# A change to a kernel

A Trainium2 kernel in raw Bass. Each change is traced through the code before it is run; then its result is given, and at the end why.

## The inputs

From the reference program:

~~~python
D_MODEL = 1024
BATCH = 1
SEQ = 512
DEPTH = 2
A_HEAD_DIM = 64
A_Q_HEADS = 8
A_KV_HEADS = 2
WINDOW = 128
ROPE_THETA = 10000.0
B_HEADS = 4
B_HEAD_DIM = 128
B_CONV = 4
B_CHUNK = 64
LRU_WIDTH = D_MODEL
LRU_BLOCKS = 4
LRU_CONV = 4
LRU_C = 8.0
D_FF = 4 * D_MODEL
A_Q_W = A_Q_HEADS * A_HEAD_DIM
A_KV_W = A_KV_HEADS * A_HEAD_DIM
B_W = B_HEADS * B_HEAD_DIM
HYB_SPLITS = (A_Q_W, A_KV_W, A_KV_W, 3 * B_W, B_W, B_HEADS, B_HEADS)
HYB_PROJ = A_Q_W + 2 * A_KV_W + 4 * B_W + 2 * B_HEADS
MIX_W = A_Q_W + B_W
N_HYB = (DEPTH + 1) // 2
N_REC = DEPTH // 2
DN_ALPHA = (2 * DEPTH) ** 0.25
DN_BETA = (8 * DEPTH) ** -0.25
LN_EPS = 1e-5
NORM_EPS = 1e-6
HEAD_DIM = 64
A_GROUPS = ((128, 1), (512, 4), (2048, 16))
A_HEADS_PER_GROUP = 4
A_HEADS = A_HEADS_PER_GROUP * len(A_GROUPS)
A_WIDTH = A_HEADS * HEAD_DIM
B_HEADS_2 = D_MODEL // HEAD_DIM
B_WIDTH = B_HEADS_2 * HEAD_DIM
N_A = DEPTH // 2
N_B = DEPTH - N_A
D_FF_2 = 2816
CONV_W = 3
ROPE_DIM = HEAD_DIM // 4
BLK = 128
def setup_inputs(seed=0):
    out = dict(first_inputs(seed))
    for name, value in second_inputs(seed + 1).items():
        if name != "x":
            out[name + "_2"] = value
    return out
def setup_inputs(seed=0):
    import zlib
    import numpy as np
    out = dict(_drawn_inputs(seed))
    spreads = {}
    factors = {'hyb_sinks': 26.336,
     'hyb_a_log': 3.104,
     'hyb_norm_w': 23.337,
     'rec_b_a': 51.386,
     'rec_b_x': 8.0,
     'conv_b_2': 4.932}
    for name, (base, spread) in spreads.items():
        noise = np.random.default_rng([zlib.crc32(name.encode()), seed]).standard_normal(out[name].shape)
        drawn = base * np.exp(spread * noise) if base else spread * noise
        out[name] = __import__('jax').numpy.asarray(drawn.astype(out[name].dtype))
    for name, factor in factors.items():
        out[name] = (out[name] * factor).astype(out[name].dtype)
    return out
~~~

## The kernel

This version passes the check below. Parts that the changes do not touch are left out, as marked.

~~~python
import numpy as np
import concourse.bass as bass
from concourse import mybir
from contextlib import ExitStack
F = mybir.dt.float32
R = mybir.dt.float32r
B16 = mybir.dt.bfloat16
ACT = mybir.ActivationFunctionType
ALU = mybir.AluOpType
AXX = mybir.AxisListType.X
T = 512
ALPHA = 4 ** 0.25
NW, AHEAD = 7, 4
VEC_SIZES = [
    ("ln1g", 16), ("ln1b", 16), ("ln2g", 16), ("ln2b", 16), ("ng", 64), ("kvn", 8),
    ("hcw", 48), ("hnw", 1), ("sink", 8), ("alog", 1), ("dtb", 1),
# ... lines 17 to 19 left out
VEC_AT = {}
_n = 0
for _name, _k in VEC_SIZES:
    VEC_AT[_name] = _n
# ... lines 24 to 30 stand in the diff
    for name, k in parts:
        out[name] = (at, k)
        at += k
    return out, at
# ... lines 35 to 39 left out
def plan_units():
    plan = [("hyb", i, 8) for i in range(23)] + [("hwo", i, 8) for i in range(8)]
# ... lines 42 to 66 left out
class Signal:
    def __init__(self, sem):
        self.sem, self.n, self.value = sem, 0, {}
    def at(self, key, by=1):
        self.n += by
        self.value[key] = self.n
        return self.sem, by
    def at_all(self, keys):
        self.n += len(keys)
        for key in keys:
            self.value[key] = self.n
        return self.sem, len(keys)
class Lane:
    def __init__(self, e):
        self.e, self.met = e, {}
    def wait_ge(self, signal, key):
        if self.e is COUNT:
            return
        value = signal.value[key]
        if self.met.get(signal, 0) < value:
            self.met[signal] = value
            self.e.wait_ge(signal.sem, value)
class Count:
    def then_inc(self, sem, by):
        return self
# ... lines 92 to 97 left out
def build_program(nc, D):
    with ExitStack() as ctx:
        def sb(name, shape, dt=F):
            return ctx.enter_context(nc.sbuf_tensor(name, shape, dt))
        signals = []
        def signal(name):
            signals.append(Signal(ctx.enter_context(nc.semaphore("s_" + name))))
            return signals[-1]
        WH = sb("WH", [128, NW, 1024], R)
        with nc.sbuf_tensor("WL", [128, NW, 1024], R) as WL:
            pass
        RAW = sb("RAW", [128, NW, 1024])
        X = sb("X", [128, 8, T])
        with nc.sbuf_tensor("XH", [128, 8, T], R) as XH, nc.sbuf_tensor("XL", [128, 8, T], R) as XL:
# ... lines 112 to 114 left out
        TM = sb("TM", [128, 8, T])
        VEC = sb("VEC", [128, NVEC])
        CST = sb("CST", [128, len(SMALL) * 128])
        COL = sb("COL", [128, 256])
        identb = sb("IDB", [128, 128], B16)[:, :]
        causal = sb("CSL", [128, 128], B16)[:, :]
        with nc.sbuf_tensor("H", [128, 32, T], R) as H:
            pass
        AR = sb("AR", [128, 32, T])
        PS = [ctx.enter_context(nc.psum_tensor(f"ps{i}", [128, T], F)) for i in range(8)]
        cst = {n: CST[:, 128 * i:128 * i + 128] for i, n in enumerate(SMALL)}
        ident, ones, onesd = cst["ident"], cst["ones"], cst["onesd"]
# ... lines 127 to 133 left out
        def vec(name, i=0, n=1, lo=0, hi=128):
            a = VEC_AT[name] + i
            return VEC[lo:hi, a:a + n]
        def c_of(base, at, name, lo=0, hi=128):
            a, k = at[name]
            return base[lo:hi, a:a + k]
        def c0(name, lo=0, hi=128):
            return c_of(Yf, at0, name, lo, hi)
        def c2(name, lo=0, hi=128):
            return c_of(ARf[:, 18 * T:], at2, name, lo, hi)
        def f32(ap):
            return ap.bitcast(F)
# ... lines 146 to 154 left out
        for u, (name, at, kb) in enumerate(PLAN):
# ... lines 156 to 184 left out
        def claim(pe, b):
            for taken, key in pe.until.pop(b, []):
                pe.wait_ge(taken, key)
# ... lines 188 to 245 left out
        x_hi, x_lo, x_mix, x_norm = signal("x_hi"), signal("x_lo"), signal("x_mix"), signal("x_norm")
# ... lines 247 to 254 left out
        at_s, at_mx, at_m, at_x, at_r, at_n = [signal("at_" + n) for n in ("s", "mx", "m", "x", "r", "n")]
        at_t, at_e, at_o, at_out = [signal("at_" + n) for n in ("t", "e", "o", "out")]
# ... lines 257 to 454 left out
                        dve.e.tensor_tensor(X[:, i, h], X[:, i, h], t, ALU.add).then_inc(*x_mix.at((("add", n), i, v)))
# ... lines 456 to 461 left out
                    pool.e.tensor_tensor(X[:, i, h], X[:, i, h], TM[:, 3 + i % 3, h], ALU.add).then_inc(*ln_p.at((n, "add", i, v)))
# ... lines 463 to 528 left out
        def norm_pool(pool, n, then=None):
# ... lines 530 to 605 left out
        def softplus_dve(dve, own, out, x, tmp):
# ... lines 607 to 621 left out
            dve.e.tensor_tensor(d, d, w, ALU.add).then_inc(*gate_dve.at((own, "d1")))
            yield
            dve.wait_ge(gate_dve, (own, "d1"))
            dve.e.reciprocal(d, d).then_inc(*gate_dve.at((own, "1/d")))
# ... lines 626 to 633 left out
            dve.e.scalar_tensor_tensor(out, x, 0.0, l, ALU.max, ALU.add).then_inc(*gate_dve.at((own, "out")))
# ... lines 635 to 638 left out
        def rope_rot_pe(pe, key, dst, rot, b=6):
# ... lines 640 to 642 left out
            pe.until[b] = [(rp_sin, key)]
        def rope_act(act, key, u, b, dst, scale, view=lambda bank: bank):
            act.wait_ge(unit_done, u)
            act.e.activation(dst, view(PS[b][:, :]), ACT.Copy, scale=scale).then_inc(*rp_in.at(key))
        def rope_pool(pool, key, dst, cos):
            pool.wait_ge(rp_rot, key)
            pool.e.tensor_tensor(dst, dst, cos, ALU.mult).then_inc(*rp_cos.at(key))
        def rope_dve(dve, key, dst, sin, tmp):
            dve.wait_ge(rp_rot, key)
            dve.e.tensor_tensor(tmp, PS[6][:, :], sin, ALU.mult).then_inc(*rp_sin.at(key))
# ... lines 653 to 758 stand in the diff
        def mix_out_pe(pe, name, n, nk, ahead=None):
            us, banks = UNIT[name], OUT_BANKS[name]
            run(ahead or beside(pe, us[:3], banks, XHS[:nk], XLS[:nk], ready_of(name, nk)))
            for i in range(4):
                if i == 3:
                    unit(pe, us[3], banks[3], XHS[:nk], XLS[:nk], ready_of(name, nk))
                pe.until[banks[i]] = [mixed((name,))(i, None)]
            last_four_pe(pe, us, XHS[:nk], XLS[:nk], ready_of(name, nk), mixed((name,)), lambda: stats_pe(pe, n, 0, True))
        def mix_take_dve(dve, name, x_was):
            us, banks = UNIT[name], OUT_BANKS[name]
            def take(m, v):
# ... lines 770 to 772 left out
                dve.e.scalar_tensor_tensor(X[:, m, c], X[:, m, c], ALPHA, PS[b][:, c], ALU.mult, ALU.add).then_inc(*x_mix.at(((name,), *earlier(m, v))))
# ... lines 774 to 900 left out
        def ffn_act(act, l, n):
# ... lines 902 to 911 left out
            for what, q in FFN_PARTS:
                if what == "up":
                    for m in range(PARTS[q]):
                        for s in range(2):
# ... lines 916 to 921 left out
                            act.e.activation(pair[s], TM[:, 6 + s, :], ACT.Identity, bias=vec("fcb", 44 * l + blk),
                                             scale=vec("fcw", 132 * l + 3 * blk + 2)).then_inc(*f_a.at((l, q, m, s)))
# ... lines 924 to 1074 left out
        QKV, Z, QA = [sl(i) for i in range(12)], [sl(12 + i) for i in range(4)], [sl(16 + i) for i in range(4)]
        KA, VA, GR, BR = sl(20), sl(21), sl(22), sl(23)
# ... lines 1077 to 1079 left out
        slide = c0("cos").bitcast(B16)[:, 0:256]
# ... lines 1081 to 1194 left out
        def hybrid_in_dve(dve):
# ... lines 1196 to 1218 left out
            def finish(m):
                dve.wait_ge(nm_rs, m)
                if m < 4:
                    dve.e.scalar_tensor_tensor(QKV[m], QKV[m], 128 ** -0.5, TM[:, 4 + m % 2, :], ALU.mult, ALU.mult).then_inc(*nm_out.at(m))
                else:
                    dve.e.tensor_tensor(QKV[m], QKV[m], TM[:, 4 + m % 2, :], ALU.mult).then_inc(*nm_out.at(m))
# ... lines 1225 to 1236 left out
            dve.e.tensor_copy(COL[:, 32:48], PS[0][:, 0:16]).then_inc(*gate_dve.at("g columns"))
            dve.e.tensor_copy(COL[:, 48:64], PS[1][:, 0:16]).then_inc(*gate_dve.at("columns"))
            dve.wait_ge(gate_act, "columns")
            dve.wait_ge(gate_dve, "columns")
            dve.e.tensor_tensor(COL[:, 64:80], COL[:, 64:80], COL[:, 48:64], ALU.mult).then_inc(*gate_dve.at("beta*g columns"))
        def hybrid_in_pool(pool):
# ... lines 1243 to 1261 stand in the diff
        spare = [sl(24 + i) for i in range(8)] + [TM[:, 5, :], TM[:, 6, :], TM[:, 7, :], Y[:, 7, :]]
        def by4(t):
            return t.rearrange("p (c i) -> p c i", c=4)
        def each(m):
            return m[:, None, :].broadcast_to([128, 4, 128])
        def along(v, h):
            return v[:, :, h:h + 1].broadcast_to([128, 4, 128])
# ... lines 1269 to 1274 stand in the diff
        def delta_pe(pe, h):
            P, Q, K, V, a_, c_, d_, e_, f_ = delta_tiles(h)
            did, dve, act, pool = d_pe[h], d_dve[h], d_act[h], d_pool[h]
            def four(key, a, b):
                for gs in CH:
                    mm = pe.e.matmul(P[:, gs], a[:, gs], b[:, gs], start=True, stop=True)
                mm.then_inc(*did.at(key))
            def turn(key, a):
# ... lines 1283 to 1288 stand in the diff
            yield
            pe.wait_ge(act, "gl")
            pe.e.matmul(P, c0("sel", 0, 4)[:, 128 * h:128 * h + 128], BR[0:4, :], start=True, stop=True).then_inc(*did.at("b"))
            yield
            pe.wait_ge(dve, "kb")
            four("kq", K, Q)
            yield
            pe.wait_ge(dve, "qk")
            four("kk", K, a_)
            yield
            pe.wait_ge(dve, "at")
            turn("tk", K)
            yield
            pe.wait_ge(act, "kc")
# ... lines 1303 to 1327 stand in the diff
            for c, gs in enumerate(CH):
                so, sn, vn = delta_state(a_, c)
                pe.wait_ge(dve, ("oc", c - 1) if c else "nw")
                mm = pe.e.matmul(P[:, 0:128], f_[:, gs], V[:, gs], start=True, stop=c == 0)
                if c:
                    pe.wait_ge(dve, ("S", c - 1))
                    mm = pe.e.matmul(P[:, 0:128], c_[:, gs], so, start=False, stop=True)
# ... lines 1335 to 1347 left out
            pe.e.matmul(P, ones, a_, start=True, stop=True).then_inc(*did.at("n"))
            pe.until[h] = [(act, "ln")]
            yield
        def delta_act(act, h):
            P, Q, K, V, a_, c_, d_, e_, f_ = delta_tiles(h)
            pe, did, dve, pool = d_pe[h], d_act[h], d_dve[h], d_pool[h]
            gl, kt = COL[:, 80 + 4 * h:84 + 4 * h], COL[:, 100 + 4 * h:104 + 4 * h]
            act.wait_ge(dve, "d0")
            act.e.activation(c_, P, ACT.Exp).then_inc(*did.at("eg"))
            act.e.activation(gl, P[:, 127:T:128], ACT.Exp).then_inc(*did.at("gl"))
            act.e.activation(kt, kt, ACT.Exp).then_inc(*did.at("kt"))
            act.wait_ge(dve, "dm")
            act.e.activation(d_, d_, ACT.Exp).then_inc(*did.at("dc"))
            yield
            yield
            yield
            yield
            act.wait_ge(pe, "tk")
            act.e.activation(K, P, ACT.Copy).then_inc(*did.at("kc"))
# ... lines 1367 to 1375 stand in the diff
            yield
            act.wait_ge(pe, "n")
            act.e.activation(c_, P, ACT.Ln, bias=EPS6, scale=1.0 / 128).then_inc(*did.at("ln"))
            act.wait_ge(did, "ln")
            act.e.activation(c_, c_, ACT.Exp, scale=-0.5).then_inc(*did.at("rs"))
            yield
            act.wait_ge(pool, "y")
            act.e.activation(XH[:, 4 + h, :], e_, ACT.Copy).then_inc(*x_hi.at(("hwo", 4 + h)))
        def delta_dve(dve, h):
            P, Q, K, V, a_, c_, d_, e_, f_ = delta_tiles(h)
# ... lines 1386 to 1389 left out
            dve.e.tensor_tensor(by4(d_), by4(P), along(gcol, h), ALU.subtract).then_inc(*did.at("d0"))
# ... lines 1391 to 1394 left out
            dve.e.tensor_tensor(a_, K, P, ALU.mult).then_inc(*did.at("kb"))
# ... lines 1396 to 1398 left out
            dve.e.tensor_tensor(d_, P, d_, ALU.mult).then_inc(*did.at("qk"))
            yield
            dve.wait_ge(pe, "kk")
            dve.wait_ge(pool, "qg")
            dve.e.tensor_tensor(c_, P, e_, ALU.mult).then_inc(*did.at("at"))
            yield
# ... lines 1405 to 1431 stand in the diff
            yield
            for c, gs in enumerate(CH):
                so, sn, vn = delta_state(a_, c)
                dve.wait_ge(pe, ("u", c))
                dve.e.tensor_copy(vn, P[:, 0:128]).then_inc(*did.at(("v", c)))
                yield
                dve.wait_ge(pe, ("o", c))
                if c == 0:
                    dve.e.tensor_copy(sn, P[:, 128:256]).then_inc(*did.at(("S", c)))
                elif c < 3:
                    dve.wait_ge(act, "gl")
                    dve.wait_ge(did, ("S", c - 1))
                    dve.e.scalar_tensor_tensor(sn, so, gl[:, c:c + 1], P[:, 128:256], ALU.mult, ALU.add).then_inc(*did.at(("S", c)))
                dve.e.tensor_copy(Q[:, gs], P[:, 256:384]).then_inc(*did.at(("oc", c)))
# ... lines 1446 to 1449 left out
            dve.e.scalar_tensor_tensor(e_, Q, vec("hnw"), c_, ALU.mult, ALU.mult).then_inc(*did.at("y"))
            dve.wait_ge(x_hi, ("hwo", 4 + h))
            dve.e.tensor_tensor(XL[:, 4 + h, :], e_, f32(XH[:, 4 + h, :]), ALU.subtract).then_inc(*x_lo.at(("hwo", 4 + h)))
        def delta_pool(pool, h):
            P, Q, K, V, a_, c_, d_, e_, f_ = delta_tiles(h)
# ... lines 1455 to 1457 left out
            pool.e.tensor_tensor(by4(d_), by4(d_), each(c0("mi")), ALU.mult).then_inc(*did.at("m1"))
            pool.wait_ge(did, "m1")
            pool.e.tensor_tensor(by4(e_), by4(d_), each(c0("ms")), ALU.mult).then_inc(*did.at("m2"))
            yield
            pool.wait_ge(act, "eg")
            pool.wait_ge(pe, "kq")
# ... lines 1464 to 1471 stand in the diff
            for _ in range(16):
                yield
            pool.wait_ge(pe, ("s", 6))
# ... lines 1475 to 1480 stand in the diff
            for _ in range(1 + 8 + 2):
                yield
            pool.wait_ge(dve, "y")
            pool.e.tensor_tensor(e_, e_, Z[h], ALU.mult).then_inc(*did.at("y"))
# ... lines 1485 to 1491 stand in the diff
                if att in over and left and rounds >= 30:
                    ahead(2)
                    left -= 2
# ... lines 1495 to 1538 stand in the diff
            pool.wait_ge(nm_out, 7)
            hybrid_rounds([delta_pool(pool, h) for h in range(4)], none(), lambda n: None)
        XR, RA = [sl(i) for i in range(8)], [sl(8 + i) for i in range(8)]
        RB, GA = [Y[:, i, :] for i in range(8)], [sl(16 + i) for i in range(8)]
        NL, P8 = COL[:, 0:8], COL[:, 48:56]
        LAM = [COL[:, 16 + 8 * i:24 + 8 * i] for i in range(4)]
# ... lines 1545 to 1575 left out
        def recurrent_act(act):
# ... lines 1577 to 1586 left out
            for half in range(2):
                for which in range(2):
                    u = rwg[2 * half + which]
                    split_hi(act, u + AHEAD)
                    for mo in range(4):
# ... lines 1592 to 1596 left out
                        act.e.activation((RB if which else RA)[m], PS[b][:, :], ACT.Sigmoid,
                                         bias=vec("rbx" if which else "rba", m)).then_inc(*(g_i if which else g_r).at(m))
# ... lines 1599 to 1699 left out
        LC, NM = COL[:, 32:80], COL[:, 80:128]
# ... lines 1701 to 1722 left out
        DIL = [(0, (0, 1)), (0, (2, 3)), (1, (0, 1)), (1, (2, 3))] + [(jb, (0, 1, 2, 3)) for jb in range(2, 6)]
        def dil_blocks(d):
            jb, ns = DIL[d]
            out, at = [], 0
            for n in ns:
                if jb < 2:
                    k0 = max(n - 1, 0)
                    w, q, k = 128 * (n + 1 - k0), slice(128 * n, 128 * n + 128), slice(128 * k0, 128 * n + 128)
                else:
                    k0, w = n, 128
# ... lines 1733 to 1738 left out
        def dil_pt(d, hp):
            jb, ns = DIL[d]
# ... lines 1741 to 1744 left out
        def dil_col(base, d, hp, n, count=1):
# ... lines 1746 to 1748 left out
        def dil_scores_pe(pe, d):
            jb, ns = DIL[d]
            blocks, width = dil_blocks(d)
            for hp in range(2):
# ... lines 1753 to 1759 left out
                else:
                    mask = band if jb < 2 else causal if jb < 4 else diag
# ... lines 1762 to 1767 left out
            for i, (n, cols, q, k, k0) in enumerate(blocks):
                for hp in range(2):
                    lo = 64 * hp
# ... lines 1771 to 1785 left out
        def dil_steps_pe(pe):
            pe.wait_ge(act_own, "masks")
            scores = [dil_scores_pe(pe, d) for d in range(8)]
# ... lines 1789 to 1906 left out
        def dil_exp_act(act, d):
            blocks, _ = dil_blocks(d)
            for hp in range(2):
# ... lines 1910 to 1912 left out
                for n, cols, *_ in blocks:
                    e = act.e.activation(dil_p(d, hp)[:, cols], PS[4 + hp][:, cols], ACT.Exp,
                                         bias=dil_col(NM, d, hp, n), accum_out=dil_col(LC, d, hp, n))
# ... lines 1916 to 1962 left out
        def dil_max_dve(dve, d):
            jb, ns = DIL[d]
            blocks, width = dil_blocks(d)
            for hp in range(2):
# ... lines 1967 to 1970 left out
                else:
                    dve.e.reduce_max(dil_col(NM, d, hp, ns[0], len(ns)), PS[4 + hp][:, :].rearrange("p (a b) -> p a b", a=len(ns)),
                                     AXX, negate=True).then_inc(*dl_m.at((d, hp)))
# ... lines 1974 to 1998 left out
                dve.e.tensor_tensor(rotated(what, jb), rotated(what, jb), c2("cos"), ALU.mult).then_inc(*rp_cosd.at(("dil", what, jb)))
# ... lines 2000 to 2066 left out
            pool.e.tensor_tensor(c2("cos"), c2("cos"), RQ, ALU.mult).then_inc(*pool_own.at("cos / rms"))
# ... lines 2068 to 2151 left out
        def fox_pt(s, hp, x=None):
# ... lines 2153 to 2187 left out
        def fox_out_pe(pe, jb, ns):
# ... lines 2189 to 2194 left out
            for n in ns:
                s = 4 * jb + n
                for x in range(n + 1):
                    for hp in range(2):
                        lo = 64 * hp
# ... lines 2200 to 2239 left out
        def fox_exp_act(act, s):
            _, n = FOX[s]
            nk = 128 * (n + 1)
            for hp in range(2):
# ... lines 2244 to 2246 left out
                act.e.activation(fox_p(s, hp)[:, 0:nk], PS[4 + hp][:, 0:nk], ACT.Exp, bias=fox_col(s, hp, 0),
                                 accum_out=fox_col(s, hp, 1)).then_inc(*fx_x.at((s, hp)))
# ... lines 2249 to 2571 left out
        block = ctx.enter_context(nc.Block())
# ... lines 2573 to 2587 left out
def shape_constants():
    f = np.float32
    idx = np.arange(128)
# ... lines 2591 to 2604 left out
    NEG = -1e30
    small[5] = np.where(idx[None, :] <= idx[:, None], 0, NEG)
    small = small.transpose(1, 0, 2).reshape(128, -1)
    def tables(half, theta):
        inv = (f(theta) ** (-np.arange(half, dtype=f) / f(half))).astype(f)
        ang = (np.arange(T, dtype=f)[:, None] * inv[None, :]).astype(f)
        cos, sin = np.ones((64, T), f), np.zeros((64, T), f)
        for k in range(2 * half):
            cos[k] = np.cos(ang[:, k % half])
            sin[k] = np.sin(ang[:, k % half])
        return np.tile(cos, (2, 1)), np.tile(sin, (2, 1))
    q, k = idx[:, None], idx[None, :]
    k2 = np.arange(256)[None, :]
    dist = q + 128 - k2
    slide = np.where((dist >= 0) & (dist < 128), 0, NEG).astype(f)
    dil1 = np.where((dist >= 0) & (dist <= 128), 0, NEG).astype(f)
    dil3 = np.where((k <= q) & ((q - k) % 4 == 0), 0, NEG).astype(f)
# ... lines 2622 to 2632 stand in the diff
        sel[h, h, :] = 1
# ... lines 2634 to 2640 stand in the diff
                    for c, parts in ((c0, C0), (c2, C2)))
def kernel(**inputs):
    import numpy as _np
# ... lines 2644 to 2646 left out
    I = {k: _np.asarray(v) for k, v in inputs.items()}
    f = _np.float32
    def units(w, kb=8):
        K, N = w.shape
        a = w.reshape(K // (128 * kb), kb, 128, N // 128, 128).transpose(0, 3, 2, 1, 4)
# ... lines 2652 to 2694 left out
    def at(v, lo):
        out = _np.zeros((128, 1), f)
        out[lo:lo + v.shape[0], 0] = v
        return out
    V = dict(
# ... lines 2700 to 2718 left out
~~~

## The check

Each version is built for the chip and then run in the instruction-level simulator with its race detector on. The run must end, and the outputs must be finite and agree with the reference within bounds. A version can fail by a data race, a semaphore race, a deadlock, NaN or inf, wrong values, a read of memory that it has not written, or a refusal by the build. The simulator fills memory that was never written with NaN and refuses most reads of bytes that still belong to an earlier tile.

## Change 1, to the kernel above

~~~diff
--- before.py
+++ after.py
@@ -24,7 +24,7 @@
     _n += _k
 NVEC = _n
 SMALL = ["ident", "onesd", "ones", "rot1", "rot2", "causal"]
-C0 = [("cos", 512), ("sin", 512), ("mi", 128), ("ms", 128), ("lv", 896), ("sel", 512), ("slide", 256)]
+C0 = [("cos", 512), ("sin", 512), ("mi", 128), ("ms", 128), ("lv", 384), ("idc", 64), ("sel", 512), ("slide", 256)]
 C2 = [("cos", 512), ("sin", 512), ("dil1", 256), ("dil3", 128), ("sel2", 256)]
 def places(parts):
     at, out = 0, {}
@@ -653,106 +653,6 @@
             dve.wait_ge(rp_sin, key)
             dve.wait_ge(rp_cos, key)
             dve.e.tensor_tensor(dst, dst, tmp, ALU.add).then_inc(*rp_out.at(key))
-        class Attention:
-            def __init__(self, tag, jobs, sbanks, tbanks, lse=False):
-                self.tag, self.jobs, self.sbanks, self.tbanks, self.lse = tag, jobs, sbanks, tbanks, lse
-            def scores(self, i):
-                return PS[self.sbanks[i % len(self.sbanks)]][:, 0:self.jobs[i]["nk"]]
-            def turned(self, i):
-                return PS[self.tbanks[i % len(self.tbanks)]]
-        def acol(i, k):
-            return COL[:, 8 * (i % 3) + k:8 * (i % 3) + k + 1]
-        def attention_pe(pe, a, out_free):
-            tag, jobs, ns, nt = a.tag, a.jobs, len(a.sbanks), len(a.tbanks)
-            n = len(jobs)
-            def scores(i):
-                j = jobs[i]
-                nk, w = j["nk"], j["mask"].shape[1]
-                if i < ns:
-                    claim(pe, a.sbanks[i])
-                else:
-                    pe.wait_ge(at_x, (tag, i - ns))
-                pe.e.matmul(a.scores(i), j["q"], j["k"], start=True, stop=False)
-                pe.e.matmul(a.scores(i)[:, nk - w:nk], identb, j["mask"], start=False, stop=True).then_inc(*at_s.at((tag, i)))
-            for i in range(ns - 1):
-                scores(i)
-            for i in range(n + 3):
-                t = i - 2
-                if 0 <= t < n:
-                    if t < nt:
-                        claim(pe, a.tbanks[t])
-                    else:
-                        pe.wait_ge(at_e, (tag, t - nt))
-                    pe.wait_ge(at_n, (tag, t))
-                    nb = jobs[t]["nk"] // 128
-                    for x in range(nb):
-                        mm = pe.e.transpose(a.turned(t)[:, 128 * x:128 * x + 128], TM[:, t % 3, 128 * x:128 * x + 128], ident)
-                    mm.then_inc(*at_t.at((tag, t)))
-                o = i - 3
-                if 0 <= o < n:
-                    j = jobs[o]
-                    out_free(o)
-                    pe.wait_ge(at_e, (tag, o))
-                    nb = j["nk"] // 128
-                    for x in range(nb):
-                        mm = pe.e.matmul(j["out"], j["v"][x], TM[:, 3 + o % 2, 128 * x:128 * x + 128], start=x == 0, stop=x == nb - 1)
-                    mm.then_inc(*at_o.at((tag, o)))
-                if i + ns - 1 < n:
-                    scores(i + ns - 1)
-                yield
-        def attention_dve(dve, a, then):
-            tag, jobs, n = a.tag, a.jobs, len(a.jobs)
-            for i in range(n + 3):
-                if i < n:
-                    j = jobs[i]
-                    if i > 2:
-                        dve.wait_ge(at_x, (tag, i - 3))
-                    dve.wait_ge(at_s, (tag, i))
-                    if "sink" in j:
-                        dve.e.reduce_max(acol(i, 4), a.scores(i), AXX).then_inc(*at_mx.at((tag, i)))
-                        dve.wait_ge(at_mx, (tag, i))
-                        dve.e.tensor_scalar(acol(i, 0), acol(i, 4), j["sink"], -1.0, ALU.max, ALU.mult).then_inc(*at_m.at((tag, i)))
-                    else:
-                        dve.e.reduce_max(acol(i, 0), a.scores(i), AXX, negate=True).then_inc(*at_m.at((tag, i)))
-                p = i - 1
-                if 0 <= p < n:
-                    j = jobs[p]
-                    t = TM[:, p % 3, 0:j["nk"]]
-                    dve.wait_ge(at_x, (tag, p))
-                    if "sink" in j:
-                        dve.e.tensor_tensor(acol(p, 1), acol(p, 1), acol(p, 2), ALU.add).then_inc(*at_r.at((tag, p, "sum")))
-                        dve.wait_ge(at_r, (tag, p, "sum"))
-                    if a.lse:
-                        dve.e.tensor_copy(j["lout"], acol(p, 1))
-                        dve.e.tensor_scalar(j["mout"], acol(p, 0), -1.0, None, ALU.mult)
-                    dve.e.reciprocal(acol(p, 3), acol(p, 1)).then_inc(*at_r.at((tag, p, "1/l")))
-                    dve.wait_ge(at_r, (tag, p, "1/l"))
-                    dve.e.tensor_scalar(t, t, acol(p, 3), None, ALU.mult).then_inc(*at_n.at((tag, p)))
-                if 0 <= i - 3 < n:
-                    then(i - 3)
-                yield
-        def attention_act(act, a, then):
-            tag, jobs, n = a.tag, a.jobs, len(a.jobs)
-            for i in range(n + 3):
-                t = i - 2
-                if 0 <= t < n:
-                    nk = jobs[t]["nk"]
-                    if t > 1:
-                        act.wait_ge(at_o, (tag, t - 2))
-                    act.wait_ge(at_t, (tag, t))
-                    act.e.activation(TM[:, 3 + t % 2, 0:nk], a.turned(t)[:, 0:nk], ACT.Copy).then_inc(*at_e.at((tag, t)))
-                if i < n:
-                    j = jobs[i]
-                    if i > 2:
-                        act.wait_ge(at_t, (tag, i - 3))
-                    act.wait_ge(at_m, (tag, i))
-                    exp = act.e.activation(TM[:, i % 3, 0:j["nk"]], a.scores(i), ACT.Exp, bias=acol(i, 0), accum_out=acol(i, 1))
-                    if "sink" in j:
-                        exp = act.e.activation(acol(i, 2), j["sink"], ACT.Exp, bias=acol(i, 0))
-                    exp.then_inc(*at_x.at((tag, i)))
-                if 0 <= i - 3 < n:
-                    then(i - 3)
-                yield
         OUT_BANKS = {"hwo": (4, 5, 6, 7), "rwo": (0, 1, 2, 4), "woa": (4, 5, 6, 7), "wob": (2, 4, 5, 7)}
         def mixed(key):
             return lambda m, v: (x_mix, (key, *earlier(m, v)))
@@ -1243,19 +1143,118 @@
             pool.wait_ge(c_c0, 0)
             for i in range(5):
                 rope_pool(pool, ("hyb", i), QKA[i], c0("cos"))
-        window_jobs = []
-        for j in range(4):
-            for hp in range(2):
-                lo = 64 * hp
-                for n in range(4):
-                    k0 = max(n - 1, 0)
-                    nk = 128 * (n + 1 - k0)
-                    window_jobs.append(dict(
-                        q=QA[j][lo:lo + 64, 128 * n:128 * n + 128], k=KA[lo:lo + 64, 128 * k0:128 * n + 128],
-                        nk=nk, v=[VA[:, 128 * c + lo:128 * c + lo + 64] for c in range(k0, n + 1)],
-                        out=PS[7][lo:lo + 64, 128 * n:128 * n + 128], sink=vec("sink", 4 * hp + j),
-                        mask=slide[:, 256 - nk:256], j=j))
-        window = Attention("win", window_jobs, (4, 5), (6,))
+        WIN = [(j, n) for j in range(4) for n in range(4)]
+        def win_keys(s):
+            _, n = WIN[s]
+            return max(n - 1, 0), 128 * (n + 1 - max(n - 1, 0))
+        def win_p(s, hp):
+            return TM[:, s % 3, 256 * hp:256 * hp + win_keys(s)[1]]
+        def win_pt(s, hp, x):
+            return TM[:, 3 + s % 2, 256 * hp + 128 * x:256 * hp + 128 * x + 128]
+        def win_cols(s, k):
+            at = 10 * (s % 3) + 2 * k
+            return COL[:, at:at + 2]
+        def window_pe(pe):
+            def scores(s):
+                j, n = WIN[s]
+                k0, nk = win_keys(s)
+                for hp in range(2):
+                    if s:
+                        pe.wait_ge(at_x, (s - 1, hp))
+                    else:
+                        claim(pe, 4 + hp)
+                    pe.e.matmul(PS[4 + hp][:, 0:nk], identb, slide[:, 256 - nk:256], start=True, stop=False)
+                for hp in range(2):
+                    lo = 64 * hp
+                    pe.e.matmul(PS[4 + hp][:, 0:nk], QA[j][lo:lo + 64, 128 * n:128 * n + 128], KA[lo:lo + 64, 128 * k0:128 * n + 128],
+                                start=False, stop=True).then_inc(*at_s.at((s, hp)))
+            def turn(s):
+                if s:
+                    pe.wait_ge(at_e, s - 1)
+                else:
+                    claim(pe, 6)
+                for hp in range(2):
+                    pe.wait_ge(at_n, (s, hp))
+                    for x in range(win_keys(s)[1] // 128):
+                        at = 256 * hp + 128 * x
+                        mm = pe.e.transpose(PS[6][:, at:at + 128], win_p(s, hp)[:, 128 * x:128 * x + 128], ident)
+                mm.then_inc(*at_t.at(s))
+            def out(s):
+                j, n = WIN[s]
+                k0, nk = win_keys(s)
+                if n == 0:
+                    if j:
+                        pe.wait_ge(x_lo, ("hwo", j - 1))
+                    else:
+                        claim(pe, 7)
+                pe.wait_ge(at_e, s)
+                for x in range(nk // 128):
+                    for hp in range(2):
+                        lo = 64 * hp
+                        mm = pe.e.matmul(PS[7][lo:lo + 64, 128 * n:128 * n + 128], VA[:, 128 * (k0 + x) + lo:128 * (k0 + x) + lo + 64],
+                                         win_pt(s, hp, x), start=x == 0, stop=x == nk // 128 - 1)
+                mm.then_inc(*at_o.at(s))
+            for i in range(len(WIN) + 3):
+                if 0 <= i - 3:
+                    out(i - 3)
+                if 0 <= i - 2 < len(WIN):
+                    turn(i - 2)
+                if i < len(WIN):
+                    scores(i)
+                yield
+        def window_dve(dve):
+            for i in range(len(WIN) + 3):
+                if 0 <= i - 1 < len(WIN):
+                    s = i - 1
+                    for hp in range(2):
+                        dve.wait_ge(at_x, (s, hp))
+                    dve.e.tensor_tensor(win_cols(s, 2), win_cols(s, 2), win_cols(s, 3), ALU.add).then_inc(*at_r.at((s, "sum")))
+                    dve.wait_ge(at_r, (s, "sum"))
+                    dve.e.reciprocal(win_cols(s, 4), win_cols(s, 2)).then_inc(*at_r.at((s, "1/l")))
+                if i < len(WIN):
+                    j, n = WIN[i]
+                    sinks = vec("sink", j, 5)[:, 0:5:4]
+                    for hp in range(2):
+                        dve.wait_ge(at_s, (i, hp))
+                        mx = dve.e.reduce_max(win_cols(i, 0)[:, hp:hp + 1], PS[4 + hp][:, 0:win_keys(i)[1]], AXX, negate=True)
+                    mx.then_inc(*at_mx.at(i))
+                    dve.wait_ge(at_mx, i)
+                    dve.e.scalar_tensor_tensor(win_cols(i, 1), sinks, -1.0, win_cols(i, 0), ALU.mult, ALU.min).then_inc(*at_m.at(i))
+                    dve.wait_ge(at_m, i)
+                    dve.e.tensor_tensor(win_cols(i, 3), sinks, win_cols(i, 1), ALU.add).then_inc(*at_m.at((i, "sinks")))
+                if 0 <= i - 3 and WIN[i - 3][1] == 3:
+                    j = WIN[i - 3][0]
+                    dve.wait_ge(x_hi, ("hwo", j))
+                    dve.e.tensor_tensor(XL[:, j, :], PS[7][:, :], f32(XH[:, j, :]), ALU.subtract).then_inc(*x_lo.at(("hwo", j)))
+                yield
+        def window_act(act):
+            for i in range(len(WIN) + 3):
+                if 0 <= i - 1 < len(WIN):
+                    s = i - 1
+                    act.wait_ge(at_r, (s, "1/l"))
+                    for hp in range(2):
+                        act.e.activation(win_p(s, hp), win_p(s, hp), ACT.Copy, scale=win_cols(s, 4)[:, hp:hp + 1]).then_inc(*at_n.at((s, hp)))
+                if 0 <= i - 2 < len(WIN):
+                    s = i - 2
+                    if s > 1:
+                        act.wait_ge(at_o, s - 2)
+                    act.wait_ge(at_t, s)
+                    nk = win_keys(s)[1]
+                    act.e.activation(TM[:, 3 + s % 2, :].rearrange("p (a b) -> p a b", a=2)[:, :, 0:nk],
+                                     PS[6][:, :].rearrange("p (a b) -> p a b", a=2)[:, :, 0:nk], ACT.Copy).then_inc(*at_e.at(s))
+                if i < len(WIN):
+                    if i > 2:
+                        act.wait_ge(at_t, i - 3)
+                    act.wait_ge(at_m, (i, "sinks"))
+                    act.e.activation(win_cols(i, 3), win_cols(i, 3), ACT.Exp)
+                    for hp in range(2):
+                        act.e.activation(win_p(i, hp), PS[4 + hp][:, 0:win_keys(i)[1]], ACT.Exp, bias=win_cols(i, 1)[:, hp:hp + 1],
+                                         accum_out=win_cols(i, 2)[:, hp:hp + 1]).then_inc(*at_x.at((i, hp)))
+                if 0 <= i - 3 and WIN[i - 3][1] == 3:
+                    j = WIN[i - 3][0]
+                    act.wait_ge(at_o, i - 3)
+                    act.e.activation(XH[:, j, :], PS[7][:, :], ACT.Copy).then_inc(*x_hi.at(("hwo", j)))
+                yield
         gcol = COL[:, 32:48].rearrange("p (c h) -> p c h", c=4)
         bcol = COL[:, 48:64].rearrange("p (c h) -> p c h", c=4)
         bgcol = COL[:, 64:80].rearrange("p (c h) -> p c h", c=4)
@@ -1269,6 +1268,12 @@
         def delta_tiles(h):
             d_, e_, f_ = spare[3 * h:3 * h + 3]
             return PS[h][:, :], QKV[h], QKV[4 + h], QKV[8 + h], XF[:, 4 + h, :], XF[:, 12 + h, :], d_, e_, f_
+        def blocks(t, half=0):
+            return t[:, 256 * half:256 * half + 256]
+        def by64(t):
+            return t.rearrange("p (c i) -> p c i", c=4)
+        def level(l):
+            return c0("lv")[:, 64 * l:64 * l + 64][:, None, :].broadcast_to([128, 4, 64])
         def delta_state(a_, c):
             return (a_[:, 128 * (c % 2):128 * (c % 2) + 128], a_[:, 128 * ((c + 1) % 2):128 * ((c + 1) % 2) + 128],
                     a_[:, 256 + 128 * (c % 2):384 + 128 * (c % 2)])
@@ -1283,6 +1288,15 @@
                 for gs in CH:
                     mm = pe.e.transpose(P[:, gs], a[:, gs], ident)
                 mm.then_inc(*did.at(key))
+            def halves(key, a, b):
+                for c in range(4):
+                    for lo in (0, 64):
+                        mm = pe.e.matmul(P[lo:lo + 64, 64 * c:64 * c + 64], a(c, lo), b(c, lo), start=True, stop=True)
+                mm.then_inc(*did.at(key))
+            def block(t, half=0):
+                return lambda c, lo: t[lo:lo + 64, 256 * half + 64 * c:256 * half + 64 * c + 64]
+            def decays(c, lo):
+                return c_[lo:lo + 64, 128 * c + lo:128 * c + lo + 64]
             claim(pe, h)
             pe.wait_ge(gate_dve, ("decay", 3))
             pe.e.matmul(P, c0("sel", 32, 36)[:, 128 * h:128 * h + 128], GR[32:36, :], start=True, stop=True).then_inc(*did.at("g"))
@@ -1303,25 +1317,33 @@
             turn("tv", V)
             yield
             pe.wait_ge(dve, "T0")
-            turn("tf", f_)
-            yield
-            for lv in range(1, 7):
+            halves("tf", block(e_, 1), lambda c, lo: ident[lo:lo + 64, lo:lo + 64])
+            yield
+            for lv in range(1, 6):
                 if lv == 1:
                     pe.wait_ge(act, "Tt0")
                 else:
                     pe.wait_ge(dve, ("T", lv - 1))
-                four(("y", lv), c_, e_)
+                halves(("y", lv), decays, block(e_))
                 yield
                 pe.wait_ge(dve, ("y", lv))
-                if lv < 6:
-                    four(("t", lv), f_, a_)
-                    yield
-                    pe.wait_ge(dve, ("Tt", lv))
-                four(("s", lv), a_, f_)
-                if lv < 6:
-                    yield
+                halves(("t", lv), block(e_, 1), block(a_))
+                yield
+                pe.wait_ge(dve, ("Tt", lv))
+                halves(("s", lv), block(a_), block(e_, 1))
+                yield
+            pe.wait_ge(dve, ("T", 5))
+            for c in range(4):
+                mm = pe.e.matmul(P[64:128, 64 * c:64 * c + 64], c_[0:64, 128 * c + 64:128 * c + 128], block(e_)(c, 0), start=True, stop=True)
+            mm.then_inc(*did.at(("y", 6)))
+            yield
+            pe.wait_ge(dve, ("y", 6))
+            for c in range(4):
+                mm = pe.e.matmul(P[0:64, 64 * c:64 * c + 64], block(a_)(c, 64), block(e_, 1)(c, 64), start=True, stop=True)
+            mm.then_inc(*did.at(("s", 6)))
             yield
             pe.wait_ge(pool, "ka")
+            pe.wait_ge(act, "fd")
             pe.wait_ge(dve, ("T", 6))
             four("w", a_, f_)
             yield
@@ -1367,9 +1389,16 @@
             yield
             yield
             act.wait_ge(pe, "tf")
-            act.e.activation(e_, P, ACT.Copy).then_inc(*did.at("Tt0"))
-            yield
-            for _ in range(17 + 1 + 8):
+            act.e.activation(blocks(e_), P[:, 0:256], ACT.Copy).then_inc(*did.at("Tt0"))
+            yield
+            for _ in range(15):
+                yield
+            act.wait_ge(dve, ("T", 5))
+            act.wait_ge(pool, "zero")
+            for lo in (0, 64):
+                fd = act.e.activation(by4(f_[lo:lo + 64, :])[:, :, lo:lo + 64], by64(blocks(e_, 1)[lo:lo + 64, :]), ACT.Copy)
+            fd.then_inc(*did.at("fd"))
+            for _ in range(2 + 1 + 8):
                 yield
             act.wait_ge(dve, ("oc", 3))
             act.e.activation(a_, Q, ACT.Square).then_inc(*did.at("sq"))
@@ -1405,27 +1434,36 @@
             yield
             dve.wait_ge(pe, "tv")
             dve.e.tensor_tensor(by4(V), by4(P), along(bcol, h), ALU.mult).then_inc(*did.at("vb"))
-            dve.wait_ge(pool, "mo")
-            dve.e.tensor_tensor(by4(f_), each(ident), by4(e_), ALU.subtract).then_inc(*did.at("T0"))
-            yield
-            yield
-            for lv in range(1, 7):
+            dve.wait_ge(did, "at")
+            for lo in (0, 64):
+                mo = dve.e.tensor_tensor(by64(blocks(a_, 1)[lo:lo + 64, :]), by4(c_[lo:lo + 64, :])[:, :, lo:lo + 64],
+                                         level(0)[lo:lo + 64], ALU.mult)
+            mo.then_inc(*did.at("pairs"))
+            dve.wait_ge(did, "pairs")
+            dve.e.tensor_tensor(by64(blocks(e_, 1)), c0("idc")[:, None, :].broadcast_to([128, 4, 64]), by64(blocks(a_, 1)),
+                                ALU.subtract).then_inc(*did.at("T0"))
+            yield
+            yield
+            for lv in range(1, 6):
                 dve.wait_ge(pe, ("y", lv))
-                dve.e.tensor_tensor(by4(a_), by4(P), each(c0("lv")[:, 128 * lv:128 * lv + 128]), ALU.mult).then_inc(*did.at(("y", lv)))
-                yield
-                if lv < 6:
-                    dve.wait_ge(pe, ("t", lv))
-                    if lv == 1:
-                        dve.wait_ge(act, "Tt0")
-                    else:
-                        dve.wait_ge(did, ("Tt", lv - 1))
-                    dve.e.tensor_tensor(e_, e_, P, ALU.subtract).then_inc(*did.at(("Tt", lv)))
-                    yield
+                dve.e.tensor_tensor(by64(blocks(a_)), by64(P[:, 0:256]), level(lv), ALU.mult).then_inc(*did.at(("y", lv)))
+                yield
+                dve.wait_ge(pe, ("t", lv))
+                if lv == 1:
+                    dve.wait_ge(act, "Tt0")
+                else:
+                    dve.wait_ge(did, ("Tt", lv - 1))
+                dve.e.tensor_tensor(blocks(e_), blocks(e_), P[:, 0:256], ALU.subtract).then_inc(*did.at(("Tt", lv)))
+                yield
                 dve.wait_ge(pe, ("s", lv))
                 dve.wait_ge(did, ("T", lv - 1) if lv > 1 else "T0")
-                dve.e.tensor_tensor(f_, f_, P, ALU.subtract).then_inc(*did.at(("T", lv)))
-                if lv < 6:
-                    yield
+                dve.e.tensor_tensor(blocks(e_, 1), blocks(e_, 1), P[:, 0:256], ALU.subtract).then_inc(*did.at(("T", lv)))
+                yield
+            dve.wait_ge(pe, ("y", 6))
+            dve.e.tensor_copy(a_[64:128, 0:256], P[64:128, 0:256]).then_inc(*did.at(("y", 6)))
+            yield
+            dve.wait_ge(pe, ("s", 6))
+            dve.e.tensor_scalar(by4(f_[0:64, :])[:, :, 64:128], by64(P[0:64, 0:256]), -1.0, None, ALU.mult).then_inc(*did.at(("T", 6)))
             yield
             dve.wait_ge(pe, "w")
             dve.e.tensor_scalar(c_, P, -1.0, None, ALU.mult).then_inc(*did.at("nw"))
@@ -1464,8 +1502,7 @@
             pool.e.tensor_tensor(Q, Q, c_, ALU.mult).then_inc(*did.at("qg"))
             yield
             yield
-            pool.wait_ge(dve, "at")
-            pool.e.tensor_tensor(by4(e_), by4(c_), each(c0("lv")[:, 0:128]), ALU.mult).then_inc(*did.at("mo"))
+            pool.e.memset(f_, 0.0).then_inc(*did.at("zero"))
             yield
             yield
             yield
@@ -1475,6 +1512,7 @@
             pool.wait_ge(act, "kc")
             pool.e.tensor_tensor(by4(a_), by4(K), along(bgcol, h), ALU.mult).then_inc(*did.at("ka"))
             pool.wait_ge(act, "kt")
+            pool.wait_ge(act, "fd")
             kt = COL[:, 100 + 4 * h:104 + 4 * h]
             pool.e.tensor_tensor(by4(e_), by4(K), kt[:, :, None].broadcast_to([128, 4, 128]), ALU.mult).then_inc(*did.at("kl"))
             yield
@@ -1485,7 +1523,7 @@
         def hybrid_rounds(heads, att, ahead):
             over, rounds, left = set(), 0, 12
             while len(over) < 5:
-                for g in heads[0:2] + ([att] if rounds % 2 else []) + heads[2:4] + [att]:
+                for g in heads[0:2] + [att] + heads[2:4]:
                     if g not in over and next(g, "end") == "end":
                         over.add(g)
                 rounds += 1
@@ -1495,44 +1533,28 @@
             ahead(left)
         def hybrid_mix_pe(pe):
             ahead = beside(pe, UNIT["hwo"][:3], OUT_BANKS["hwo"], XHS, XLS, ready_of("hwo"))
-            def out_free(i):
-                j = window_jobs[i]["j"]
-                if j:
-                    pe.wait_ge(x_lo, ("hwo", j - 1))
-                else:
-                    claim(pe, 7)
             def go(n):
-                for i, b in enumerate(window.sbanks):
-                    pe.until.setdefault(b, [(at_x, ("win", 30 + i))])
-                pe.until.setdefault(6, [(at_e, ("win", 31))])
+                for hp in range(2):
+                    pe.until.setdefault(4 + hp, [(at_x, (15, hp))])
+                pe.until.setdefault(6, [(at_e, 15)])
                 run(ahead, n)
             pe.wait_ge(act_own, "slide")
             pe.wait_ge(rp_out, ("hyb", 4))
             pe.wait_ge(ev_act, UNIT["hyb"][22])
             pe.wait_ge(nm_out, 7)
-            hybrid_rounds([delta_pe(pe, h) for h in range(4)], attention_pe(pe, window, out_free), go)
+            hybrid_rounds([delta_pe(pe, h) for h in range(4)], window_pe(pe), go)
             pe.until[7] = [(x_lo, ("hwo", 3))]
             return ahead
         def hybrid_mix_act(act):
-            def then(i):
-                j = window_jobs[i]["j"]
-                if i % 8 == 7:
-                    act.wait_ge(at_o, ("win", i))
-                    act.e.activation(XH[:, j, :], PS[7][:, :], ACT.Copy).then_inc(*x_hi.at(("hwo", j)))
-            hybrid_rounds([delta_act(act, h) for h in range(4)], attention_act(act, window, then),
+            hybrid_rounds([delta_act(act, h) for h in range(4)], window_act(act),
                           lambda n: split_hi(act, UNIT["hwo"][0] + AHEAD))
         def hybrid_mix_dve(dve):
-            def then(i):
-                j = window_jobs[i]["j"]
-                if i % 8 == 7:
-                    dve.wait_ge(x_hi, ("hwo", j))
-                    dve.e.tensor_tensor(XL[:, j, :], PS[7][:, :], f32(XH[:, j, :]), ALU.subtract).then_inc(*x_lo.at(("hwo", j)))
             dve.wait_ge(gate_dve, "beta*g columns")
-            hybrid_rounds([delta_dve(dve, h) for h in range(4)], attention_dve(dve, window, then),
+            hybrid_rounds([delta_dve(dve, h) for h in range(4)], window_dve(dve),
                           lambda n: split_lo(dve, UNIT["hwo"][0] + AHEAD))
         def hybrid_mix_pool(pool):
             def none():
-                for _ in range(len(window_jobs) + 3):
+                for _ in range(len(WIN) + 3):
                     yield
             pool.wait_ge(gate_dve, "beta*g columns")
             pool.wait_ge(act_own, ("z", 3))
@@ -2622,11 +2644,14 @@
     j, i = q, k
     mi = (i >= j).astype(f)
     ms = (i > j).astype(f)
+    row, col = idx[:, None] % 64, np.arange(64)[None, :]
     lv = []
-    for l in range(7):
+    for l in range(6):
+        j, i = (row, col) if l == 0 else (col, row)
         b = 1 << l
         lv.append(((i // (2 * b) == j // (2 * b)) & (i // b % 2 == 1) & (j // b % 2 == 0)).astype(f))
-    lv = np.concatenate([lv[0]] + [m.T for m in lv[1:]], 1)
+    lv = np.concatenate(lv, 1)
+    idc = (row == col).astype(f)
     sel = np.zeros((128, 4, 128), f)
     sel2 = np.zeros((128, 2, 128), f)
     for h in range(4):
@@ -2634,7 +2659,7 @@
         sel[32 + h, h, :] = 1
         sel2[h, h // 2, 64 * (h % 2):64 * (h % 2) + 64] = 1
     cos, sin = tables(32, 10000.0)
-    c0 = dict(cos=cos, sin=sin, mi=mi, ms=ms, lv=lv, sel=sel.reshape(128, -1), slide=slide)
+    c0 = dict(cos=cos, sin=sin, mi=mi, ms=ms, lv=lv, idc=idc, sel=sel.reshape(128, -1), slide=slide)
     cos, sin = tables(8, 500000.0)
     c2 = dict(cos=cos, sin=sin, dil1=dil1, dil3=dil3, sel2=sel2.reshape(128, -1))
     return small, *(np.ascontiguousarray(np.concatenate([c[n] for n, _ in parts], 1), dtype=f)
~~~

### Trace

1. The hunks in order.
- `C0`: `lv` shrinks from 896 to 384, `idc` takes 64, and the total falls from 2944 to 2496 columns.
- `Attention`, `acol` and `attention_*` are removed.
- The window is rewritten as `WIN` (16 steps) on PS[4] to PS[7], TM 0 to 4, COL 0 to 29 and the `at_*` signals.
- `blocks`, `by64`, `level` are added.
- `delta_pe` gets 64-wide `halves`, a split last level and a wait on "fd".
- `delta_act` narrows "Tt0" and adds "fd" into `f_`.
- `delta_dve` takes over the pair mask, keeps T in `e_` half 1, and writes the corner into `f_` at ("T", 6).
- `delta_pool` loses "mo", gains `memset(f_, 0.0)` as "zero", and waits "fd" before "kl".
- `hybrid_rounds` runs `att` once per round, and the mix wrappers follow.
- `shape_constants` builds `lv` 128x384 and `idc` 128x64.

2. Constants. Six levels of 64 columns give 384, and `level(5)` ends at column 384. `idc` is 64 wide. Both are in `c0` under the names `places` uses. Sizes agree.

3. Window columns. `at = 10 * (s % 3) + 2 * k` with k up to 4 ends at column 29, below `COL[:, 32:48]`. `vec("sink", j, 5)[:, 0:5:4]` at j = 3 reads sinks 3 and 7, inside 8. The old index was `4 * hp + j`, the same pair. The value min(-sink, -max) is the negated maximum, and sink plus that is the exponent wanted.

4. Window trips. At i = 0, PE claims 4 and 5, writes the mask with `start=True`, then adds the scores. DVE waits `at_s` (0,0) and (0,1), forms columns 0, 1 and 3, and ACT waits (0,"sinks"). At i = 1, DVE waits `at_x` (0,hp), then signals "1/l"; ACT scales both tiles. PE `scores(1)` waits `at_x` (0,hp). At i = 2, `turn(0)` waits `at_n` (0,hp). At i = 3, `out(0)` waits `at_e` 0. Each wait looks to the same iteration or an earlier one. A middle trip, i = 7: `out(4)` has n = 0 and j = 1, and waits `x_lo` ("hwo", 0), which DVE produces at i = 6. The last, i = 18: `out(15)`, then ACT and DVE finish j = 3. No cycle appears.

5. Is window storage reused too early? `win_p` slot i%3 is guarded by `act.wait_ge(at_t, i - 3)`, and `win_pt` by `at_o` s-2. Column 4 of step s is rewritten after DVE saw `at_s` of s, issued behind PE's `at_n` of s-2, so the scaling of s-3 is past. PS[6] is guarded by `at_e` s-1. In PS[7] the two hp groups interleave, but they write partitions 0-63 and 64-127. The Trainium skill's PSUM page clears bits per bank and quadrant, so neither start disturbs the other's sum. These closures hold.

6. Delta segment counts. PE: g 0, b 1, kq 2, kk 3, tk 4, tv 5, tf 6, y1 7, then three per level to s5 at 21, y6 22, s6 23, w 24. The old loop gave the same total. ACT: "Tt0" at 6, fifteen more yields to 22, where it needs ("T", 5) from DVE's 21, then 11 yields instead of the remainder of 26; 15 + 11 = 26. DVE keeps its count too. The window now ends near round 19, before `rounds >= 30`. Deadlock finds no support here.

7. Half-block operands. `halves` takes both operands from the same 64 partitions and writes P at the same `lo`; the two row tiles land in different quadrants of one bank. At y6 rows 0-63 feed P[64:128], after DVE consumed s5; at s6 rows 64-127 feed P[0:64], after `wait_ge(dve, ("y", 6))`. PSUM reads are by ACT or DVE only, each with one PSUM tensor. `a_` half 1 is rewritten after "at", whose DVE issue waited for pe "kk", the last reader of `a_`. The pool's "kl" overwrites `e_` after s6 and "fd", so both readers of T are past.

8. Who writes `f_`, and in which order? There are three writers:
- pool: `pool.e.memset(f_, 0.0).then_inc(*did.at("zero"))`, all 128 partitions, 512 columns;
- ACT: the diagonal blocks, after `act.wait_ge(dve, ("T", 5))` and `act.wait_ge(pool, "zero")`;
- DVE: `tensor_scalar(by4(f_[0:64, :])[:, :, 64:128], ...)` as ("T", 6), after `dve.wait_ge(pe, ("s", 6))`.

ACT's write is ordered after the memset. ACT's and DVE's blocks are disjoint (for partitions 0-63, columns 0-63 against 64-127 of each chunk). PE's "w" waits "ka", "fd" and ("T", 6), so it reads after all three. DVE against the memset remains: does anything DVE waits for come after "zero"?

9. Follow it backwards for head 0. DVE ("T", 6) waits pe ("s", 6). PE issued that after dve ("y", 6), which waits pe ("y", 6), which waits dve ("T", 5). Down the levels the waits are PE on DVE and DVE on PE; at level 1 PE waits act "Tt0", which waited only pe "tf". "tf" waits dve "T0". T0 formerly stood behind `dve.wait_ge(pool, "mo")`; the change replaced it with `dve.wait_ge(did, "at")` and "pairs", DVE's own signals. DVE's last printed pool wait is "qg", before "zero" in the pool's stream.

10. Could another head or the window carry the order? The pool issues qg in all heads at least a round before any "zero", two yields apart. A pool wait by PE is "ka" at segment 24, after s6 at 23 in every head. ACT's first wait on "zero" is at 22, and between there and round 23 neither PE nor DVE waits on ACT's "fd"; PE's wait on it is also at 24. The window lists no pool signal and is over by then. `ahead` starts at round 30. The DVE lines between "at" and ("T", 6) are all printed. Lines 1386 to 1398 left out precede "at" and cannot wait on a later "zero" without changing, since the name "zero" is new. No path exists, for any of the four heads.

11. In time the memset probably runs far earlier, since DVE's corner follows some twenty handoffs. That is timing, not order. The pool and the DVE are separate instruction streams, and the architecture page of the Trainium skill says they synchronize only through semaphores, with unsynced access to the same memory a hazard. The overlap is partitions 0-63, columns 64-127 of each chunk, written by both.

12. Remaining places. The `f_` tiles for heads 2 and 3 are TM[:, 5, :] and Y[:, 7, :]; the pool enters after `nm_out` 7 and "beta*g columns", so TM 5's earlier DVE readers are past, and c0 ends at column 2496, inside Y tile 4. The scale column with `ACT.Copy` is a [128,1] pointer, which the ScalarE page allows for ACTIVATE generally.

13. Weighing. The window and the level arithmetic close. The one open pair is the pool memset of `f_` against DVE's ("T", 6) corner write, unordered on every schedule because the "mo" wait went and no wait on "zero" reached DVE or PE before it. Values would likely still be right, so the race detector is the expected first report.

Verdict before the run: it fails with a data race (chance of passing: 13 in 100).

### Result

The version failed with a data race.

~~~text
RaceCondition: Single-core race (core 0)
WRITE(AR) without proper synchronization with prior op WRITE(AR) which is Pool instruction #26, but this WRITE is only synchronized with Pool instructions through #25.
Prior Instruction I-22647 :  PL Memset out=[dt.float32@AR_set+13312:[[16384, 128], [1, 512]]] mode=Const constant=0  update:S[s_d_pool0]++1
Current Instruction I-18707 : DVE TensorScalarPtr wait:S[s_d_pe0]>=24 out=[dt.float32@AR_set+13376:[[16384, 64], [128, 4], [1, 64]]] in=[dt.float32@ps0_set:[[512, 64], [1, 256]], -1] op0=AluOpType.mult reverse0=False op1=AluOpType.bypass reverse1=False apply_transpose=False is_tensor_scalar_addr=False is_scalar_tensor_tensor=False is_tensor_tensor_scan=False negate_second_output=False  update:S[s_d_dve0]++1
~~~

## Trying a fix

Step 9 found it: prior I-22647 is head 0's memset "zero" (Pool #26, AR+13312, f_); current I-18707 is its ("T", 6) write at AR+13376, synchronized only through Pool #25. The repair must order that DVE write after "zero"; a direct wait serves every head.

~~~diff
--- before.py
+++ after.py
@@ -1464,4 +1464,5 @@
             yield
             dve.wait_ge(pe, ("s", 6))
+            dve.wait_ge(pool, "zero")
             dve.e.tensor_scalar(by4(f_[0:64, :])[:, :, 64:128], by64(P[0:64, 0:256]), -1.0, None, ALU.mult).then_inc(*did.at(("T", 6)))
             yield
~~~

The wait puts each head's corner write after its whole memset; ACT already waits for "zero", and its blocks are disjoint from the corner. The pool reaches "zero" before it waits for pe ("s", 6), so no cycle forms, and later pool increments follow the counted one. No segment or space total changes. The remaining risk is a hidden fault at left-out earlier users of f_ or of COL 24 to 29, which seems smaller than the chance of a pass. Chance of passing: 82 in 100.

The patched version passed the check.

The pass confirms, for the check, that the wait closes the pair and that no hidden fault shows at the places the forecast doubted; the patched version was not run on a chip. It cures the fault and keeps all of the change. It gives up only the freedom of the corner write to start before the memset ends. A DVE wait on ACT's "fd" at the same place would also order it, with more order than needed.

## Why change 1 failed

The deciding rule, from the architecture page of the Trainium skill and applied by the race detector, is that engines synchronize only through semaphores. Before the change all printed delta writes of `f_` were DVE's, so no memset on another engine could meet them.

A chip is exposed too: a late memset would erase the corner before "w" reads it. Whether the timing ever allows that was not run.

The trace in hindsight. The forecast before the first run was right. Steps 8 to 10 decided it. The result confirms the pair for head 0. Heads 1 to 3 run the same code; no message was shown for them.

Recounted and holding: 2944 to 2496 columns, COL 0 to 29, window trips 0 to 18, s6 at segment 23, w at 24, and 15 + 11 = 26.

Step 10 touched left-out DVE lines but closed them by their place before "at". Step 13's "Values would likely still be right" was not tested, because the run stopped at the race. The patched version's pass settles, for the check, the doubts on the window, the deadlock and the half-block operands. The trace named no second fault, and the pass shows none.

To carry over. When a change adds a memset on one engine to a tile that other engines then fill in parts, trace each writer separately back to the memset's increment, directly or through a chain of waits. A wait held by one writer, or by the later reader, does not by itself order another writer.
